# A change to a kernel

A Trainium2 kernel in raw Bass. Each change is traced through the code before it is run; then its result is given, and at the end why.

## The inputs

From the reference program:

~~~python
D_MODEL = 1024
BATCH = 1
SEQ = 1024
DEPTH = 1
DEC_BATCH = 8
DEC_SEQ = 16
PAST_LEN = 128
CHUNK = 64
WINDOW = 128
W_CHUNKS = WINDOW // CHUNK
HEAD_DIM = 64
N_HEADS = D_MODEL // HEAD_DIM
N_KV_HEADS = 4
GROUP = N_HEADS // N_KV_HEADS
Q_DIM = N_HEADS * HEAD_DIM
KV_DIM = N_KV_HEADS * HEAD_DIM
D_CONV = D_MODEL
CONV_W = 3
D_FF = ((8 * D_MODEL // 3 + 255) // 256) * 256
EPS = 1e-6
NEG_INF = -1e30
SCALE = HEAD_DIM ** -0.5
SPLITS = list(np.cumsum([D_CONV, D_CONV, D_CONV, Q_DIM, KV_DIM, KV_DIM, D_MODEL]))
IN_COLS = 3 * D_CONV + Q_DIM + 2 * KV_DIM + 2 * D_MODEL
kernel_name = "hybrid_shortconv_swa_sink_stream_step"
_drawn_inputs = setup_inputs
def setup_inputs(seed: int = 0) -> dict:
    key = jax.random.key(seed)
    ks = jax.random.split(key, 18)
    f32 = jnp.float32
    cache_len = min(WINDOW, PAST_LEN)
    nrm = lambda k, shape, s: jax.random.normal(k, shape, f32) * s
    return {
        "x_prompt": nrm(ks[0], (BATCH, SEQ, D_MODEL), 1.0),
        "x_sample": nrm(ks[1], (DEC_BATCH, DEC_SEQ, D_MODEL), 1.0),
        "state_conv": nrm(ks[2], (DEPTH, DEC_BATCH, CONV_W - 1, D_CONV), 1.0),
        "cache_k": nrm(ks[3], (DEPTH, DEC_BATCH, cache_len, N_KV_HEADS, HEAD_DIM), 1.0),
        "cache_v": nrm(ks[4], (DEPTH, DEC_BATCH, cache_len, N_KV_HEADS, HEAD_DIM), 1.0),
        "norm_mix_w": 1.0 + nrm(ks[5], (DEPTH, D_MODEL), 0.02),
        "w_in": nrm(ks[6], (DEPTH, D_MODEL, IN_COLS), D_MODEL ** -0.5),
        "conv_w": nrm(ks[7], (DEPTH, CONV_W, D_CONV), CONV_W ** -0.5),
        "q_norm_w": 1.0 + nrm(ks[8], (DEPTH, HEAD_DIM), 0.02),
        "k_norm_w": 1.0 + nrm(ks[9], (DEPTH, HEAD_DIM), 0.02),
        "sinks": nrm(ks[10], (DEPTH, N_HEADS), 0.5),
        "w_out": nrm(ks[11], (DEPTH, D_MODEL, D_MODEL), D_MODEL ** -0.5),
        "norm_ffn_w": 1.0 + nrm(ks[12], (DEPTH, D_MODEL), 0.02),
        "w_gate": nrm(ks[13], (DEPTH, D_MODEL, D_FF), D_MODEL ** -0.5),
        "w_up": nrm(ks[14], (DEPTH, D_MODEL, D_FF), D_MODEL ** -0.5),
        "w_down": nrm(ks[15], (DEPTH, D_FF, D_MODEL), D_FF ** -0.5),
    }
def setup_inputs(seed=0):
    import zlib
    import numpy as np
    out = dict(_drawn_inputs(seed))
    spreads = {}
    factors = {'q_norm_w': 8.0, 'sinks': 64.0, 'norm_ffn_w': 4.287}
    for name, (base, spread) in spreads.items():
        noise = np.random.default_rng([zlib.crc32(name.encode()), seed]).standard_normal(out[name].shape)
        drawn = base * np.exp(spread * noise) if base else spread * noise
        out[name] = __import__('jax').numpy.asarray(drawn.astype(out[name].dtype))
    for name, factor in factors.items():
        out[name] = (out[name] * factor).astype(out[name].dtype)
    return out
~~~

## The kernel

This version passes the check below. Parts that the changes do not touch are left out, as marked.

~~~python
from contextlib import ExitStack
import numpy as np
import concourse.bass as bass
from concourse import mybir
F32, F32R, BF16 = mybir.dt.float32, mybir.dt.float32r, mybir.dt.bfloat16
ALU = mybir.AluOpType
ACT = mybir.ActivationFunctionType
AX_X = mybir.AxisListType.X
P = 128
D = 1024
SEQ = 1024
DEC_B, DEC_T = 8, 16
TOK = SEQ + DEC_B * DEC_T
NT = TOK // P
NG = 3
G = TOK // NG
KT = D // P
HD = 64
NH, NKV = D // HD, 4
NV = NKV * HD
D_FF = 2816
FC = 256
NCH = D_FF // FC
EPS = 1e-6
NEG = -1e30
# ... lines 26 to 31 left out
UW = UP0 + DEC_B * (2 + DEC_T)
# ... lines 33 to 40 left out
STEPS = 8
SLOTS = 3 * STEPS
PASSES = ((0, 0), (0, 1), (1, 0))
DU = 5
# ... lines 45 to 49 left out
TILE_COL = {0: 0, 2: P, 1: 2 * P, 3: 3 * P, 4: 0, 6: P, 8: 2 * P, 5: 3 * P, 7: 4 * P}
SECOND = (((2 * P, 0, 2 * P),), ((3 * P, 0, 2 * P), (2 * P + HD, 2 * P, HD)))
MIX = ((0, 1, 0, P), (2, 3, P, P), (4, 5, 0, P), (6, 7, P, P), (8, 8, 2 * P, HD))
# ... lines 53 to 88 left out
def build(nc, io):
    ctx = ExitStack()
    with ctx:
        def sb(name, shape, dt=F32):
            return ctx.enter_context(nc.sbuf_tensor(name, shape, dt))
        def sem(name):
            return ctx.enter_context(nc.semaphore(name))
        def overlay(name, nbytes, *groups):
            out = []
            for group in groups:
                with ExitStack() as inner:
                    out.append([inner.enter_context(nc.sbuf_tensor(n, s, d)) for n, s, d in group])
            ctx.enter_context(nc.sbuf_tensor(name, [P, nbytes // 4], F32))
            return out
        (xs, xc, [_, xc_f]) = overlay(
            "xs_space", 2 * KT * TOK * 4,
            [("x_hi", [P, KT, TOK], F32R), ("x_lo", [P, KT, TOK], F32R)],
            [("xc_hi", [P, 7, 4, 320], F32R), ("xc_lo", [P, 7, 4, 320], F32R)],
            [("xc_pad", [P, 7, 4, 320], F32), ("xc_full", [P, 7, 4, 320], F32)])
        ([O], [xn_f, wbc_f, raw_f0, raw_f1, ring_o]) = overlay(
            "o_space", KT * TOK * 4,
# ... lines 110 to 136 stand in the diff
        ([raw0, raw1, w_hi0, w_lo0, w_hi1, w_lo1], [ring_w, h_act0, h_act1], [_, _, gate0, _, gate1],
         [_, junk]) = overlay(
            "w_space", 6 * SLAB * 4,
            [("w_raw0", [P, SLAB], F32), ("w_raw1", [P, SLAB], F32), ("w_hi0", [P, SLAB], F32R), ("w_lo0", [P, SLAB], F32R),
             ("w_hi1", [P, SLAB], F32R), ("w_lo1", [P, SLAB], F32R)],
            [("ring_w", [P, 1, 2, 512], F32R), ("h_act0", [P, 2, 2, 640], F32R), ("h_act1", [P, 2, 2, 640], F32R)],
# ... lines 143 to 149 left out
        u2_f = sb("u2", [P, 320])
        ident = sb("ident", [P, P])
        ones2 = sb("ones2", [P, 2])
        ones1 = sb("ones1", [P, 1])
        tails = sb("tails", [P, KT, 2 + 2 * DEC_B])
        stT = sb("stT", [P, DEC_B, 2, KT])
        cwT = sb("cwT", [P, 3, KT])
        qnw = sb("qnw", [P, 1])
        knw = sb("knw", [P, 1])
        eps = sb("eps", [P, 1])
        sinkb = sb("sinkb", [P, NH])
        sinkS = sb("sinkS", [P, 2])
        neghalf = sb("neghalf", [P, 9])
        ss = sb("ss", [P, NT])
        sd = sb("sd", [P, NT])
# ... lines 165 to 177 stand in the diff
        cache_in = [sem("cache_in0"), sem("cache_in1")]
        wbc_in = sem("wbc_in")
        consts_made = sem("consts_made")
        w_hi, w_lo = sem("w_hi_ready"), sem("w_lo_ready")
        sq_done, sd_done, rms_done, xn_ready = sem("sq_done"), sem("sd_done"), sem("rms_done"), sem("xn_ready")
        xw_ready = sem("xw_ready")
# ... lines 184 to 190 left out
        pads_done, masks_done = sem("pads_done"), sem("masks_done")
        qs_staged, sq_staged, k_step = sem("qs_staged"), sem("sq_staged"), sem("k_step")
        qk_staged, v_staged = sem("qk_staged"), sem("v_staged")
        s0_done, s0_used, rs_ready = sem("s0_done"), sem("s0_used"), sem("rs_ready")
        s1_done, s2_done, s3_done = sem("scores_done"), sem("probsT_done"), sem("pv_done")
        soft_done, exp_done, p_ready = sem("soft_done"), sem("exp_done"), sem("p_ready")
        pt_ready, o_done = sem("pt_ready"), sem("o_done")
# ... lines 198 to 220 left out
        cache_k = io["cache_k"][0].rearrange("b n h d -> b n (h d)")
        cache_v = io["cache_v"][0].rearrange("b n h d -> b n (h d)")
# ... lines 223 to 256 left out
        def mix_cols(buf, i, first, count):
            _, _, off, w = MIX[i]
# ... lines 259 to 263 left out
        def _(sp):
            def load(slab, halves_of):
                if not (isinstance(slab.n, int) and slab.n < 2):
                    sp.wait_ge(w_lo, slab.n - 1)
                for dst, src in halves_of:
                    sp.dma_start(dst, src).then_inc(raw_in[slab.slot], 16)
            def cols(slab, w, c0):
                dst = raw[slab.slot][:, :].rearrange("p (k c) -> p k c", k=KT)
                load(slab, [(dst[:, h:h + 4, :], w[:, h:h + 4, bass.ds(c0, P)]) for h in (0, 4)])
            def x_tile(t):
                sp.dma_start(X[:, t, :], xp[t] if t < NT - 1 else xsm).then_inc(x_in[t], 16)
# ... lines 275 to 279 left out
            sp.dma_start(wbc_p[:, :], io["norm_mix_w"][0].partition_broadcast(P)).then_inc(wbc_in, 16)
# ... lines 281 to 287 left out
            with sp.Fori(0, 2) as i:
                for j in range(4):
                    slab = Slab(Q_SLAB + j, 4, i)
                    dst = raw[slab.slot][:, :].rearrange("p (k s c) -> p k s c", k=KT, s=2)
                    load(slab, [(dst[:, :, h, :], w_q[:, :, bass.ds(i, 1), h, j, :].rearrange("p k a d -> p k (a d)"))
                                for h in range(2)])
            def pair_loads(i):
                for jj in range(2):
                    for c, off in enumerate((H_OFF, C_OFF, B_OFF, GC_OFF)):
                        cols(Slab(PAIR_SLAB + 4 * jj + c, 10, i), w_in, off + (2 * i + jj) * P)
                for jj in range(2):
                    cols(Slab(PAIR_SLAB + 8 + jj, 10, i), w_in, GA_OFF + (2 * i + jj) * P)
            with sp.Fori(0, 2) as i:
                pair_loads(i)
            with sp.Fori(2, 4) as i:
                pair_loads(i)
            def rows(slab, w, k0, hf):
                load(slab, [(raw[slab.slot][:, k * 512:(k + 1) * 512],
# ... lines 306 to 312 stand in the diff
            for c in range(4):
                for hf in range(2):
                    rows(Slab(OUT_SLAB + 2 * c + hf), w_out, 2 * c, hf)
            sp.wait_ge(m_lo, 4)
            sp.dma_start(wbc_f[:, :], io["norm_ffn_w"][0].partition_broadcast(P)).then_inc(wbc_in, 16)
            def raw_is_free(r):
                if r >= 2:
                    sp.wait_ge(f_lo, SLOT0[r - 1])
            def load_pair(p, c, m):
# ... lines 322 to 324 left out
                for k in range(0, KT, 2):
                    dst = raw_f[r % 2][:, k * FC:(k + 2) * FC].rearrange("p (k c) -> p k c", k=2)
                    sp.dma_start(dst, w[:, k:k + 2, c * FC:(c + 1) * FC]).then_inc(f_raw[r % 2], 16)
# ... lines 328 to 335 left out
            def store_rows(p):
                row0 = ROW0[down_unit(p, NCH - 1)]
                for hf in range(2):
                    for n, t in enumerate(PASS_TILES[p]):
                        sp.wait_ge(y_free, row0 + len(PASS_TILES[p]) * hf + n + 1)
                        dst = yp[t] if t < NT - 1 else ysm
                        sp.dma_start(dst[:, hf * 512:(hf + 1) * 512], X[:, t, hf * 512:(hf + 1) * 512]).then_inc(y_out, 16)
# ... lines 343 to 352 left out
            sp.wait_ge(y_out, 16 * 2 * NT)
        @block.gpsimd
        def _(gp):
            gp.memset(ident[:, :], 0.0).then_inc(consts_made, 1)
            gp.wait_ge(consts_made, 1)
            gp.affine_select(out=ident[:, :], in_=ident[:, :], compare_op=ALU.not_equal, fill=1.0, base=0,
                             pattern=[[-1, P]], channel_multiplier=1).then_inc(consts_made, 1)
            gp.memset(eps[:, :], EPS).then_inc(consts_made, 1)
            gp.memset(blockones[:, :], 0.0).then_inc(consts_made, 1)
# ... lines 362 to 365 left out
            for s in range(2):
                half = slice(HD * s, HD * (s + 1))
                gp.memset(blockones[half, half], 1.0).then_inc(consts_made, 1)
                gp.memset(ones2[half, s:s + 1], 1.0).then_inc(consts_made, 1)
# ... lines 370 to 377 left out
            for s in range(2):
                gp.dma_start(qnw[HD * s:HD * (s + 1), :], io["q_norm_w"].rearrange("a d -> d a")).then_inc(const_in, 16)
                gp.dma_start(knw[HD * s:HD * (s + 1), :], io["k_norm_w"].rearrange("a d -> d a")).then_inc(const_in, 16)
            gp.dma_start(sinkb[:, :], io["sinks"][0].partition_broadcast(P)).then_inc(const_in, 16)
            sink_rows = io["sinks"][0].rearrange("(a r) -> r a", a=2)
            for r in range(8):
                gp.dma_start(sinkS[DEC_T * r:DEC_T * (r + 1), :], sink_rows[r].partition_broadcast(DEC_T),
                             allow_slow_non_contiguous=True).then_inc(const_in, 16)
            split_lo(Slab(2))
            gp.wait_ge(norm_lo, 2 * NT)
            gp.memset(V[:, 0, :], 0.0).then_inc(pads_done, 1)
            for a in range(2):
# ... lines 390 to 412 stand in the diff
            gp.dma_start(io["new_v_prompt"][0, 0].rearrange("n h d -> n (h d)"), V[:, NT - 1, :]).then_inc(small_out, 16)
            gp.dma_start(io["new_v_sample"][0].rearrange("b n h d -> (b n) (h d)"), V[:, NT, :]).then_inc(small_out, 16)
            with gp.Fori(0, 2) as i:
                for j in range(4):
                    split_lo(Slab(Q_SLAB + j + 1, 4, i))
            def stage(i, t):
                par, q = t % 2, STEPS * i + t
# ... lines 420 to 424 left out
                blocks = bass.ds(4 * i, 4)
                q_t = O[:, blocks, t * P:(t + 1) * P]
# ... lines 427 to 429 left out
                for s in range(2):
                    own = ones2[:, s:s + 1].broadcast_to([P, 4 * DEC_T]).rearrange("p (h c) -> p h c", h=4)
                    gp.tensor_tensor(qs[:, par, s, :, :], q_s, own, ALU.mult).then_inc(qs_staged, 1)
                gp.wait_ge(qs_staged, 2 * q + 2)
                q_bd = qs[:, par, :, :, :].rearrange("p s h c -> p (s h c)")
                gp.tensor_tensor(sqs[:, :, :, :].rearrange("p s h c -> p (s h c)"), q_bd, q_bd, ALU.mult)\
                    .then_inc(sq_staged, 1)
                for dst in (k_hi[:, par, :], k_full[:, :]):
                    ins = gp.tensor_tensor(dst, kT[:, bass.ds(i, 1), t * P:(t + 2) * P].rearrange("p a k -> p (a k)"),
                                           qnw[:, :].broadcast_to([P, 2 * P]), ALU.mult)
                ins.then_inc(k_step, 1)
                if t >= 1:
                    gp.wait_ge(s1_done, 3 * (q - 1) + 2)
                gp.wait_ge(k_step, q + 1)
                gp.tensor_tensor(k_lo[:, :], k_full[:, :], k_hi[:, par, :].bitcast(F32), ALU.subtract)
                gp.tensor_tensor(q_lo[:, :, :], q_t, q_hi[:, par, :, :].bitcast(F32), ALU.subtract).then_inc(qk_staged, 1)
                gp.wait_ge(s0_used, q + 1)
                gp.tensor_tensor(rs[:, par, :], ms[:, par, :], neghalf[:, :], ALU.pow).then_inc(rs_ready, 1)
# ... lines 448 to 454 stand in the diff
            gp.wait_ge(pads_done, 3)
            gp.wait_ge(const_in, 16 * 15)
            gp.wait_ge(consts_made, 11)
            with gp.Fori(0, 2) as i:
                stage(i, 0)
                for t in range(STEPS):
                    split_lo(Slab(PAIR_SLAB + t + 1, 10, i))
                    if t + 1 < STEPS:
                        stage(i, t + 1)
                for jj in range(2):
                    split_lo(Slab(PAIR_SLAB + 9 + jj, 10, i))
# ... lines 466 to 498 left out
        def _(act):
            def split_hi(slab, *free):
# ... lines 501 to 503 left out
                act.activation(ws[slab.slot][0][:, :], raw[slab.slot][:, :], ACT.Copy).then_inc(w_hi, 1)
            def norm_squares(ph, t):
# ... lines 506 to 511 left out
                act.activation(scratch, X[:, t, :], ACT.Square, accum_out=ss[:, t:t + 1]).then_inc(sq_done, 1)
            def norm_roots(ph, t0, t1):
                act.wait_ge(sq_done, (NT + 6) * ph + t1 + 1)
                act.activation(sd[:, t0:t1], ss[:, t0:t1], ACT.Sqrt, bias=eps[:, :], scale=1.0 / D).then_inc(sd_done, t1 - t0)
# ... lines 516 to 518 left out
            def norm_hi_part(t):
                for h in range(2):
                    idx = 2 * t + h
                    act.wait_ge(nT_done, idx + 1)
                    src = banks[:, norm_bank(t, h), :].rearrange("p (k c) -> p k c", k=4)
                    act.activation(xs[0][:, 4 * h:4 * h + 4, t * P:(t + 1) * P], src, ACT.Copy).then_inc(norm_hi, 1)
# ... lines 525 to 529 left out
            def v_rows(t):
                act.wait_ge(v_ready, t + 1)
                act.activation(V[:, 1 + t, :], banks[:, t % DU, 0:NV], ACT.Copy).then_inc(v_done, 1)
# ... lines 533 to 545 left out
            def k_root(w):
# ... lines 547 to 549 left out
                act.activation(kr[:, w % 3, :], banks[:, 3 + w % 2, 0:G], ACT.Sqrt, bias=eps[:, :],
                               scale=1.0 / HD).then_inc(k_sd, 1)
            for w in range(6):
                g = w % 3
                act.wait_ge(gemm_ready, w + 1)
                if w >= 2:
                    act.wait_ge(k_ms, w - 1)
                act.activation(S[:, w % 2, :], banks[:, g, 0:G], ACT.Square).then_inc(sq_done, 1)
                k_root(w)
# ... lines 559 to 566 stand in the diff
                for j in range(4):
                    split_hi(Slab(Q_SLAB + j + 1, 4, i), "f", Q_FEAT + 4 * i + j - 1)
                    for g in range(NG):
                        act.wait_ge(gemm_ready, 3 * (Q_FEAT + 4 * i + j) + g + 1)
                        act.activation(O[:, bass.ds(4 * i + j, 1), g * G:(g + 1) * G].rearrange("p a c -> p (a c)"),
                                       banks[:, g, 0:G], ACT.Copy).then_inc(bank_free[g], 1)
            act.wait_ge(kout_done, 1)
            act.dma_start(io["new_k_prompt"][0, 0].rearrange("n h d -> n (h d)"), kout[:, 0, :]).then_inc(kstore_out, 16)
            act.dma_start(io["new_k_sample"][0].rearrange("b n h d -> (b n) (h d)"), kout[:, 1, :])\
                .then_inc(kstore_out, 16)
            def out_attention(i, t, u):
                z = SLOTS * i + 3 * t + u
                act.wait_ge(s3_done, z + 1)
                if u < 2:
# ... lines 581 to 603 stand in the diff
                bank = banks[:, g, 0:G]
                jj, kind = (c // 4, c % 4) if c < 8 else (c - 8, 4)
                if kind == 0:
                    act.wait_ge(gemm_ready, 3 * f + g + 1)
                    act.wait_ge(kstore_out, 32)
                    act.wait_ge(merged, 6 * i + 1)
                    act.activation(A[:, jj, g * G:(g + 1) * G], bank, ACT.Copy).then_inc(bank_free[g], 1)
                elif kind >= 3:
                    e = 12 * i + (3 * jj if kind == 3 else 6 + 3 * jj) + g
                    act.wait_ge(gemm_ready, 3 * f + g + 1)
                    slot = (3 * jj + g) % 2
                    if c > 3 or g > 1:
                        act.wait_ge(sg_used, e - 1)
                    act.activation(S[:, slot, :], bank, ACT.Tanh, scale=0.5).then_inc(bank_free[g], 1)
# ... lines 618 to 635 left out
            def merged_hi(c):
# ... lines 637 to 641 left out
                act.activation(acts[c % 2][:, :, 0, :], O[:, 2 * c:2 * c + 2, :], ACT.Copy).then_inc(m_hi, 1)
# ... lines 643 to 655 left out
            def slot_hi(n):
# ... lines 657 to 673 left out
                act.activation(slot_view(n, 0), slot_source(n), ACT.Copy).then_inc(f_hi, 1)
            def mix_hi(i):
                t0, t1, _, _ = MIX[i]
                act.wait_ge(tr_done, 2 * (t1 + 1))
                for x, name in ((B11, "B11"), (B21, "B21"), (B22, "B22")):
                    act.activation(mix_cols(xc_f, i, x, 1), mix_block(i, name), ACT.Copy).then_inc(xc_copy, 1)
                act.wait_ge(xc_copy, 3 * i + 3)
                act.activation(mix_cols(xc[0], i, 0, 3), mix_cols(xc_f, i, 0, 3), ACT.Copy).then_inc(xc_hi, 1)
# ... lines 682 to 702 left out
            def pair(p, c, m):
# ... lines 704 to 720 left out
                else:
                    act.wait_ge(c11_done, q + 1)
                    act.wait_ge(h_mul, 3 * (ci + 1))
                    act.activation(h_act[ci % 2][:, 0, :, 0:2 * nb], g[:, :, 0:2 * nb], ACT.Copy).then_inc(h_hi, 1)
# ... lines 725 to 746 left out
        def _(dve):
            def norm_scale(ph, t):
# ... lines 749 to 751 left out
                dve.reciprocal(rms[:, t:t + 1], sd[:, t:t + 1]).then_inc(rms_done, 1)
# ... lines 753 to 757 left out
                dve.scalar_tensor_tensor(out=xn[:, t % 2, :], in0=X[:, t, :], scalar=rms[:, t:t + 1], in1=wbc[:, :],
                                         op0=ALU.mult, op1=ALU.mult).then_inc(xn_ready, 1)
            def norm_lo_part(t):
                for h in range(2):
                    idx = 2 * t + h
                    dve.wait_ge(norm_hi, idx + 1)
                    src = banks[:, norm_bank(t, h), :].rearrange("p (k c) -> p k c", k=4)
                    where = (slice(None), slice(4 * h, 4 * h + 4), slice(t * P, (t + 1) * P))
                    dve.tensor_tensor(xs[1][where], src, xs[0][where].bitcast(F32), ALU.subtract).then_inc(norm_lo, 1)
# ... lines 767 to 774 left out
            for w in range(6):
                a, g = divmod(w, 3)
                dve.wait_ge(k_sd, w + 1)
                dve.reciprocal(kr[:, w % 3, :], kr[:, w % 3, :]).then_inc(k_rs, 1)
                dve.wait_ge(k_rs, w + 1)
                dve.scalar_tensor_tensor(out=kT[:, a, P + g * G:P + (g + 1) * G], in0=banks[:, g, 0:G], scalar=knw[:, :],
                                         in1=kr[:, w % 3, :], op0=ALU.mult, op1=ALU.mult).then_inc(bank_free[g], 1)
# ... lines 782 to 787 left out
            def after_s0(i, t):
                q, par = STEPS * i + t, t % 2
                dve.wait_ge(s0_done, q + 1)
                dve.tensor_scalar(ms[:, par, :], banks[:, 7, 0:9], HD * EPS, None, ALU.add)
                dve.tensor_scalar(ks[:, par, :], banks[:, 7, P:2 * P], qnw[:, :], None, ALU.mult).then_inc(s0_used, 1)
            def out_transposed(i, t, u):
                z = SLOTS * i + 3 * t + u
                dve.wait_ge(s2_done, z + 1)
                n = 4 * P if u < 2 else P
                dst = PT[:, :, :, :].rearrange("p k h q -> p k (h q)")[:, :, 0:n]
                dve.tensor_copy(dst, banks[:, 5:7, 0:n]).then_inc(pt_ready, 1)
            def softmax_bias(i, t, u):
                z, par = SLOTS * i + 3 * t + u, t % 2
                n = 4 if u < 2 else 1
# ... lines 802 to 829 stand in the diff
            def sample_view(buf, off):
                return buf[:, UP0:UW].rearrange("p (b c) -> p b c", b=DEC_B)[:, :, off:off + DEC_T]
            def sample_cols(a):
                return a[:, SEQ:TOK].rearrange("p (b c) -> p b c", b=DEC_B)
            def conv(i, jj, g):
                lo, hi = u_parts(g)
                base = 18 * i + 3 * (3 * jj + g)
                dve.wait_ge(bank_free[g], PAIR_FEAT + 10 * i + 4 * jj + 2)
                for k in range(3):
                    w = cwT[:, k, bass.ds(2 * i + jj, 1)]
                    if k:
                        dve.wait_ge(conv_step, base + k)
                    parts = [(A[:, jj, lo:hi], U[:, lo + k:hi + k])]
                    if g == 2:
                        parts.append((sample_cols(A[:, jj, :]), sample_view(U, k)))
                    for y, src in parts:
                        if k == 0:
                            ins = dve.tensor_scalar(y, src, w, None, ALU.mult)
                        else:
                            ins = dve.scalar_tensor_tensor(out=y, in0=src, scalar=w, in1=y, op0=ALU.mult, op1=ALU.add)
                    ins.then_inc(conv_step, 1)
                if g == 2:
                    j = bass.ds(2 * i + jj, 1)
                    dve.tensor_copy(tails[:, j, 0:2].rearrange("p a r -> p (a r)"), U[:, UP0 - 2:UP0])
                    dve.tensor_copy(tails[:, j, 2:].rearrange("p a (b r) -> p (a b) r", r=2),
                                    sample_view(U, 2)[:, :, DEC_T - 2:DEC_T]).then_inc(tail_step, 1)
            def unit(i, c, g):
                f = PAIR_FEAT + 10 * i + c
                bank = banks[:, g, 0:G]
                jj, kind = (c // 4, c % 4) if c < 8 else (c - 8, 4)
                a = A[:, jj, g * G:(g + 1) * G]
                if kind == 1:
# ... lines 862 to 867 left out
                    ins = dve.tensor_tensor(U[:, 2 + lo:2 + hi], bank[:, 0:hi - lo], A[:, jj, lo:hi], ALU.mult)
                    if g == 2:
                        ins = dve.tensor_tensor(sample_view(U, 2),
                                                bank[:, hi - lo:G].rearrange("p (b c) -> p b c", b=DEC_B),
                                                sample_cols(A[:, jj, :]), ALU.mult)
                    ins.then_inc(bank_free[g], 1)
                elif kind == 2:
                    dve.wait_ge(gemm_ready, 3 * f + g + 1)
                    dve.wait_ge(conv_step, 18 * i + 9 * (jj + 1))
                    dve.tensor_tensor(a, bank, a, ALU.mult).then_inc(bank_free[g], 1)
                elif kind == 3:
                    dve.wait_ge(bank_free[g], f + 1)
                    dve.scalar_tensor_tensor(out=a, in0=S[:, (3 * jj + g) % 2, :], scalar=1.0, in1=a, op0=ALU.add,
                                             op1=ALU.mult).then_inc(sg_used, 1)
                elif kind == 4:
# ... lines 883 to 885 left out
                    dve.wait_ge(o_done, SLOTS * min2(i))
                    dve.scalar_tensor_tensor(out=o, in0=S[:, (3 * jj + g) % 2, :], scalar=1.0, in1=o, op0=ALU.add,
                                             op1=ALU.mult).then_inc(sg_used, 1)
                    dve.wait_ge(sg_used, e + 1)
                    dve.tensor_tensor(o, o, a, ALU.add).then_inc(merged, 1)
# ... lines 891 to 894 left out
            dve.memset(U[:, 0:2], 0.0).then_inc(merged, 1)
# ... lines 896 to 991 left out
            def pair(p, c, m):
# ... lines 993 to 1002 left out
                if m == 0:
# ... lines 1004 to 1007 left out
                    for at, src, w in SECOND[p]:
                        ins = dve.tensor_tensor(g[:, 0, at:at + w], banks[:, 3, src:src + w], u2[:, src:src + w], ALU.add)
# ... lines 1010 to 1016 left out
                for at, src, w in SECOND[p]:
                    ins = dve.tensor_tensor(g[:, 1, at:at + w], u3[:, src:src + w], g[:, 1, at:at + w], ALU.mult)
# ... lines 1019 to 1025 left out
                for at, src, w in SECOND[p]:
                    ins = dve.tensor_tensor(g[:, 0, at:at + w], tmp[:, src:src + w], g[:, 0, at:at + w], ALU.mult)
# ... lines 1028 to 1091 left out
        def _(pe):
            def feature_unit(slot, free, g, hooks={}, bank=None):
# ... lines 1094 to 1096 left out
                for kt in range(KT):
                    if kt in hooks:
                        hooks[kt]()
                    for n, (w, x) in enumerate(PASSES):
                        mm = pe.matmul(banks[:, bank, 0:G], ws[slot][w][:, kt * P:(kt + 1) * P],
                                       xs[x][:, kt, g * G:(g + 1) * G],
                                       start=(kt == 0 and n == 0), stop=(kt == KT - 1 and n == 2))
                mm.then_inc(gemm_ready, 1)
            def norm_transpose(t):
                pe.wait_ge(xn_ready, t + 1)
                for h in range(2):
# ... lines 1108 to 1110 left out
                    for k in range(4):
                        kt = 4 * h + k
                        mm = pe.transpose(banks[:, norm_bank(t, h), k * P:(k + 1) * P],
                                          xn_p[:, t % 2, kt * P:(kt + 1) * P], ident[:, :])
                    mm.then_inc(nT_done, 1)
            pe.wait_ge(consts_made, 11)
            def v_unit(t, half):
                for k in range(KT // 2):
                    for n, (w, x) in enumerate(PASSES):
                        mm = pe.matmul(banks[:, t % DU, 0:NV], xs[x][:, 4 * half + k, t * P:(t + 1) * P],
# ... lines 1121 to 1133 left out
            for t in range(NT):
# ... lines 1135 to 1139 left out
                mm = v_unit(t, 0)
# ... lines 1141 to 1144 left out
                elif t == NT - 1:
                    mm.then_inc(v_half_used, 1)
# ... lines 1147 to 1165 left out
            pe.transpose(banks[:, 5, P:P + 24], rows_cw, ident[0:24, 0:24]).then_inc(smallT, 1)
            for t in range(2):
                for a in range(2):
                    mm = pe.transpose(banks[:, 6, (2 * t + a) * P:(2 * t + a + 1) * P],
                                      kT[:, a, (NT - 1 + t) * P:(NT + t) * P], ident[:, :])
            mm.then_inc(kt_ready, 1)
# ... lines 1172 to 1178 stand in the diff
                    pe.matmul(banks[:, 7, 2 * h:2 * h + 2], sqst[:, h, :], ones2[:, :], start=True, stop=True)
                pe.matmul(banks[:, 7, 8:9], sqs[:, :, :, :].rearrange("p s h c -> p (s h c)"), ones1[:, :],
                          start=True, stop=True)
                pe.transpose(banks[:, 7, P:2 * P], ck[:, par, :], ident[:, :]).then_inc(s0_done, 1)
            def s1(i, t, u):
                z, par = SLOTS * i + 3 * t + u, t % 2
                if 3 * t + u:
                    pe.wait_ge(exp_done, z)
# ... lines 1187 to 1199 stand in the diff
                        for n, (q_part, k_part) in enumerate(((q_hi[:, par, b, :], k_hi[:, par, :]),
                                                              (q_hi[:, par, b, :], k_lo[:, :]),
                                                              (q_lo[:, b, :], k_hi[:, par, :]))):
                            for s in range(2):
                                half = slice(HD * s, HD * (s + 1))
                                mm = pe.matmul(scores[:, 2 * s + jj, :], q_part[half], k_part[half],
                                               start=False, stop=(jj == 1 and n == 2), skip_group_check=True)
                else:
# ... lines 1208 to 1214 stand in the diff
                                       qs[:, par, :, :, :].rearrange("p s h c -> p (s h c)"), keys,
                                       start=False, stop=(k == 1), skip_group_check=True)
                mm.then_inc(s1_done, 1)
            def s2(i, t, u):
                z = SLOTS * i + 3 * t + u
                pe.wait_ge(p_ready, z + 1)
                for k in range(2):
                    for h in range(4 if u < 2 else 1):
                        mm = pe.transpose(banks[:, 5 + k, h * P:(h + 1) * P], Pb[:, (3 * t + u) % 2, h, k * P:(k + 1) * P],
                                          ident[:, :])
                mm.then_inc(s2_done, 1)
            def s3(i, t, u, s0_before=None):
                z, par = SLOTS * i + 3 * t + u, t % 2
                pe.wait_ge(v_staged, STEPS * i + t + 1)
                pe.wait_ge(pt_ready, z + 1)
                if 3 * t + u:
                    pe.wait_ge(o_done, z)
                if s0_before is not None:
                    pe.wait_ge(s0_used, STEPS * i + s0_before + 1)
                if u < 2:
                    for s in range(2):
                        for k in range(2):
                            for e in range(2):
                                mm = pe.matmul(banks[HD * e:HD * (e + 1), 7, s * P:(s + 1) * P],
# ... lines 1239 to 1253 stand in the diff
                    f = PAIR_FEAT + 10 * i + t
                    for u in range(3):
                        before = None if 3 * t + u == 0 else ((t, u - 1) if u else (t - 1, 2))
                        s1(i, t, u)
                        def middle():
                            if before is not None:
                                s2(i, *before)
                            if u == 2 and t + 1 < STEPS:
# ... lines 1262 to 1281 left out
            for h in range(2):
                pe.wait_ge(bank_free[h], OUT_FEAT)
                for k in range(4):
                    mm = pe.transpose(banks[0:2 + 2 * DEC_B, h, k * P:(k + 1) * P], tails[:, 4 * h + k, :], ident[:, :])
                mm.then_inc(tailsT, 1)
            def row_unit(bank, slot, act_slot, t):
                for k in range(2):
                    for n, (w, x) in enumerate(PASSES):
                        mm = pe.matmul(banks[:, bank, :], acts[act_slot][:, k, x, t * P:(t + 1) * P],
                                       ws[slot][w][:, k * 512:(k + 1) * 512],
                                       start=(k == 0 and n == 0), stop=(k == 1 and n == 2))
                mm.then_inc(d_ready, 1)
# ... lines 1294 to 1306 left out
            def mix_transposes(i):
# ... lines 1308 to 1315 left out
                for t in sorted({t0, t1}):
                    pe.wait_ge(xn_ready, NT + t + 1)
                    for h in range(2):
                        for k in range(4):
                            kt = 4 * h + k
                            mm = pe.transpose(banks[:, 2 * (t - t0) + h, k * P:(k + 1) * P],
                                              xn_f[:, t % 2, kt * P:(kt + 1) * P], ident[:, :])
                        mm.then_inc(tr_done, 1)
# ... lines 1324 to 1332 left out
            def product(p, q, n, j, start):
                pe.wait_ge(f_lo, n + 1)
                nb, bank = HALF[p], BANK_OF_PROD[j]
                for k in range(4):
                    for z, (w, x) in enumerate(PASSES):
                        mm = pe.matmul(banks[:, bank, 0:nb], ring(n)[:, w, k * P:(k + 1) * P],
# ... lines 1339 to 1364 left out
            def down(p, c, between={}):
# ... lines 1366 to 1368 left out
                for hf in range(2):
                    pe.wait_ge(f_lo, SLOT0[r] + 2 * hf + 2)
                    for z, t in enumerate(tiles):
# ... lines 1372 to 1374 left out
                        for k in range(2):
                            for o, (w, x) in enumerate(PASSES):
                                rows = h_act[ci % 2][:, x, k, TILE_COL[t]:TILE_COL[t] + P]
                                mm = pe.matmul(banks[:, 4 + n % 4, :], rows, ring(SLOT0[r] + 2 * hf + k)[:, w, :],
# ... lines 1379 to 1398 left out
def kernel(**inputs):
# ... lines 1400 to 1403 left out
    for name in _INS:
        a = np.ascontiguousarray(inputs[name])
        arrays[f"in_{name}"] = a
        io[name] = nc.dram_tensor(f"in_{name}", a.shape, mybir.dt.from_np(a.dtype), kind="ExternalInput").ap()
    for name, shape in _OUTS:
        io[name] = nc.dram_tensor(f"out_{name}", shape, F32, kind="ExternalOutput").ap()
# ... lines 1410 to 1412 left out
~~~

## The check

Each version is built for the chip and then run in the instruction-level simulator with its race detector on. The run must end, and the outputs must be finite and agree with the reference within bounds. A version can fail by a data race, a semaphore race, a deadlock, NaN or inf, wrong values, a read of memory that it has not written, or a refusal by the build. The simulator fills memory that was never written with NaN and refuses most reads of bytes that still belong to an earlier tile.

## Change 1, to the kernel above

~~~diff
--- before.py
+++ after.py
@@ -110,27 +110,27 @@
             [("O", [P, KT, TOK], F32)],
             [("xn_f", [P, 2, D], F32), ("wbc_f", [P, D], F32), ("raw_f0", [P, 2048], F32), ("raw_f1", [P, 2048], F32),
              ("ring_o", [P, 2, 2, 512], F32R)])
-        ([X], [V, kT, q_hi, k_hi, vst, ck, cv, ks, ksmp, vsmp, qs, mask, window, halves, ones_row]) = overlay(
+        ([X], [V, kT, q_hi, k_hi, vst, ck, cv, ks, vsmp, qs, mask, window]) = overlay(
             "x_space", NT * D * 4,
             [("X", [P, NT, D], F32)],
             [("V", [P, NT + 1, NKV * HD], F32), ("kT", [P, 2, P + TOK], F32),
              ("q_hi", [P, 2, 4, P], F32R), ("k_hi", [P, 2, 2 * P], F32R), ("v_stage", [P, 2, 2, P], F32),
-             ("cache_k_rows", [P, 2, P], F32), ("cache_v_rows", [P, 2, P], F32), ("cache_kT", [P, 2, P], F32),
-             ("sample_kT", [P, P], F32), ("sample_v", [P, P], F32), ("q_sample", [P, 2, 2, 4, DEC_T], F32),
-             ("mask", [2, 3, 2 * P], BF16), ("window", [1, 2 * P - DEC_T], BF16),
-             ("halves", [2, P], BF16), ("ones_row", [1, P], BF16)])
+             ("cache_k_rows", [P, 2, P], F32), ("cache_v_twice", [P, 2, 2, 2, HD], F32),
+             ("cache_kT", [P, 2, P], F32), ("sample_v_twice", [P, 2, 2, HD], F32), ("q_sample", [P, 2, 2, 4, DEC_T], F32),
+             ("mask", [P, 3, 2 * P], BF16), ("window", [P, 2 * P - DEC_T], BF16)])
         act_bytes = 2 * 2 * TOK * 4
-        ([xn_p, scratch_p, wbc_p, blockones], [Pb, PT, sqst, sqs, q_lo, k_lo], [act0], [S_f, ring_s, p1_f]) = overlay(
+        ([xn_p, scratch_p, wbc_p, blockones], [Pb, PT, sqst, sqs, q_lo, k_lo, ksmp], [act0], [S_f, ring_s, p1_f]) = overlay(
             "act0_space", act_bytes,
             [("xn_p", [P, 2, D], F32), ("scratch_p", [P, D], F32), ("wbc_p", [P, D], F32), ("blockones", [P, P], F32)],
             [("probs", [P, 2, 4, 2 * P], F32), ("probsT", [P, 2, 4, P], F32), ("q_sq", [P, 4, P], F32),
              ("q_sample_sq", [P, 2, 4, DEC_T], F32),
-             ("q_lo", [P, 4, P], F32R), ("k_lo", [P, 2 * P], F32R)],
+             ("q_lo", [P, 4, P], F32R), ("k_lo", [P, 2 * P], F32R), ("sample_kT", [P, P], F32)],
             [("act0", [P, 2, 2, TOK], F32R)],
             [("w_sums", [P, 2, 3, 512], F32), ("ring_s", [P, 1, 2, 512], F32R), ("prod1", [P, 320], F32)])
-        ([A, U, S, k_full], [act1], [ring_a, u3_f]) = overlay(
+        ([A, U, S, k_full, halves], [act1], [ring_a, u3_f]) = overlay(
             "act1_space", act_bytes,
-            [("branch", [P, 2, TOK], F32), ("u", [P, UW], F32), ("gate", [P, 2, G], F32), ("k_full", [P, 2 * P], F32)],
+            [("branch", [P, 2, TOK], F32), ("u", [P, UW], F32), ("gate", [P, 2, G], F32), ("k_full", [P, 2 * P], F32),
+             ("halves", [P, P], BF16)],
             [("act1", [P, 2, 2, TOK], F32R)],
             [("ring_a", [P, 4, 2, 512], F32R), ("u3", [P, 320], F32)])
         acts = [act0, act1]
@@ -165,13 +165,14 @@
         rms = sb("rms", [P, NT])
         ms = sb("ms", [P, 2, 9])
         rs = sb("rs", [P, 2, 9])
-        soft = sb("soft", [P, 9, 4])
+        soft = sb("soft", [P, 3, 4])
         kr = A[:, 0, :].rearrange("p (r g) -> p r g", r=NG)
         kout = A[:, 1, 0:4 * P].rearrange("p (t c) -> p t c", t=2)
         rows_st, rows_cw = A[:, 1, 4 * P:5 * P], A[0:24, 1, 5 * P:6 * P]
         tout = U[0:2 + 2 * DEC_B, 0:D]
         banks = ctx.enter_context(nc.psum_tensor("banks", [P, 8, 512], F32))
         scores = banks[:, 3:5, :].rearrange("p b (h k) -> p (b h) k", k=2 * P)
+        stats = banks[:, 7, 2 * P:2 * P + 6 * 4].rearrange("p (k h) -> p k h", h=4)
         const_in = sem("const_in")
         x_in = [sem(f"x_in{t}") for t in range(NT)]
         raw_in = [sem("raw_in0"), sem("raw_in1")]
@@ -306,7 +307,7 @@
                              w[:, bass.ds(k0 + k, 1), hf * 512:(hf + 1) * 512].rearrange("p a c -> p (a c)"))
                             for k in range(2)])
             sp.wait_ge(o_done, 2 * SLOTS)
-            sp.wait_ge(cache_in[0], 32 * (STEPS + 1))
+            sp.wait_ge(cache_in[0], 48 * (STEPS + 1))
             sp.wait_ge(small_out, 32)
             for t in range(NT):
                 x_tile(t)
@@ -390,23 +391,28 @@
                 gp.memset(kT[:, a, 0:P], 0.0).then_inc(pads_done, 1)
             gp.memset(mask[:, :, :], 0.0).then_inc(masks_done, 1)
             gp.memset(halves[:, :], 1.0).then_inc(masks_done, 1)
-            gp.memset(ones_row[:, :], 1.0).then_inc(masks_done, 1)
-            gp.memset(window[:, :], NEG).then_inc(masks_done, 1)
-            gp.wait_ge(masks_done, 4)
-            for v in (1, 2):
-                gp.affine_select(out=mask[:, v, :], in_=mask[:, v, :], compare_op=ALU.is_ge, fill=NEG, base=0,
-                                 pattern=[[1, 2 * P]], channel_multiplier=-HD).then_inc(masks_done, 1)
-            gp.affine_select(out=mask[:, 0, :], in_=mask[:, 0, :], compare_op=ALU.is_ge, fill=NEG, base=-P,
-                             pattern=[[1, 2 * P]], channel_multiplier=0).then_inc(masks_done, 1)
-            gp.affine_select(out=halves[:, :], in_=halves[:, :], compare_op=ALU.is_ge, fill=0.0, base=0,
-                             pattern=[[1, P]], channel_multiplier=-HD).then_inc(masks_done, 1)
-            gp.memset(window[:, P - DEC_T:P], 0.0).then_inc(masks_done, 1)
-            gp.wait_ge(masks_done, 9)
-            for v in range(3):
-                gp.affine_select(out=mask[:, v, :], in_=mask[:, v, :], compare_op=ALU.is_ge, fill=NEG, base=3 * HD - 1,
-                                 pattern=[[-1, 2 * P]], channel_multiplier=HD).then_inc(masks_done, 1)
-            gp.affine_select(out=halves[:, :], in_=halves[:, :], compare_op=ALU.is_ge, fill=0.0, base=HD - 1,
-                             pattern=[[-1, P]], channel_multiplier=HD).then_inc(masks_done, 1)
+            gp.memset(window[:, :], 0.0).then_inc(masks_done, 1)
+            gp.wait_ge(masks_done, 3)
+            gp.memset(window[0:2, 0:P - DEC_T], NEG).then_inc(masks_done, 1)
+            gp.memset(window[0:2, P:2 * P - DEC_T], NEG).then_inc(masks_done, 1)
+            for s in range(2):
+                own = slice(HD * s, HD * (s + 1))
+                for v in (1, 2):
+                    gp.affine_select(out=mask[own, v, :], in_=mask[own, v, :], compare_op=ALU.is_ge, fill=NEG, base=0,
+                                     pattern=[[1, 2 * P]], channel_multiplier=-HD).then_inc(masks_done, 1)
+                gp.affine_select(out=mask[own, 0, :], in_=mask[own, 0, :], compare_op=ALU.is_ge, fill=NEG, base=-P,
+                                 pattern=[[1, 2 * P]], channel_multiplier=0).then_inc(masks_done, 1)
+                gp.affine_select(out=halves[own, :], in_=halves[own, :], compare_op=ALU.is_ge, fill=0.0, base=0,
+                                 pattern=[[1, P]], channel_multiplier=-HD).then_inc(masks_done, 1)
+            gp.wait_ge(masks_done, 13)
+            for s in range(2):
+                own = slice(HD * s, HD * (s + 1))
+                for v in range(3):
+                    gp.affine_select(out=mask[own, v, :], in_=mask[own, v, :], compare_op=ALU.is_ge, fill=NEG, base=3 * HD - 1,
+                                     pattern=[[-1, 2 * P]], channel_multiplier=HD).then_inc(masks_done, 1)
+                gp.affine_select(out=halves[own, :], in_=halves[own, :], compare_op=ALU.is_ge, fill=0.0, base=HD - 1,
+                                 pattern=[[-1, P]], channel_multiplier=HD).then_inc(masks_done, 1)
+            gp.wait_ge(masks_done, 21)
             split_lo(Slab(3))
             split_lo(Slab(4))
             gp.wait_ge(v_done, NT)
@@ -448,7 +454,8 @@
                 if t == 0:
                     gp.tensor_tensor(ksmp[:, :], kT[:, bass.ds(i, 1), SEQ + P:SEQ + 2 * P].rearrange("p a k -> p (a k)"),
                                      qnw[:, :].broadcast_to([P, P]), ALU.mult)
-                    gp.tensor_copy(vsmp[:, :], V[:, NT, bass.ds(i * P, P)])
+                    gp.tensor_copy(vsmp[:, :, :, :], V[:, NT, bass.ds(i * P, P)].rearrange("p (s a d) -> p s a d", s=2, a=1)
+                                   .broadcast_to([P, 2, 2, HD]))
                 gp.tensor_copy(vst[:, par, :, :], V[:, t:t + 2, bass.ds(i * P, P)]).then_inc(v_staged, 1)
             for g in range(NG):
                 gp.wait_ge(bank_free[g], Q_FEAT + 4)
@@ -559,8 +566,10 @@
                 if w == 2:
                     split_hi(Slab(4), "f", 0)
             def cache_loads(i, t):
-                for cache, dst in ((cache_k, ck), (cache_v, cv)):
-                    act.dma_start(dst[:, t % 2, :], cache[t][:, bass.ds(i * P, P)]).then_inc(cache_in[t % 2], 16)
+                act.dma_start(ck[:, t % 2, :], cache_k[t][:, bass.ds(i * P, P)]).then_inc(cache_in[t % 2], 16)
+                for a in range(2):
+                    act.dma_start(cv[:, t % 2, :, a, :], cache_v[t][:, bass.ds(i * P, P)]
+                                  .rearrange("p (s d) -> p s d", s=2)).then_inc(cache_in[t % 2], 16)
             act.wait_ge(norm_lo, 2 * NT)
             cache_loads(0, 0)
             with act.Fori(0, 2) as i:
@@ -581,23 +590,29 @@
                     dst = O[:, bass.ds(4 * i, 4), t * P:(t + 1) * P].rearrange("p (s b) q -> p s b q", s=2)[:, :, u, :]
                     src = banks[:, 7, 0:2 * P].rearrange("p (b q) -> p b q", b=2)
                 else:
-                    dst = O[:, bass.ds(4 * i, 4), SEQ + t * DEC_T:SEQ + (t + 1) * DEC_T]
-                    src = banks[:, 7, 0:4 * DEC_T].rearrange("p (b q) -> p b q", b=4)
+                    for e in range(2):
+                        half = slice(HD * e, HD * (e + 1))
+                        dst = O[half, bass.ds(4 * i, 4), SEQ + t * DEC_T:SEQ + (t + 1) * DEC_T]
+                        src = banks[half, 7, 0:P].rearrange("p (b e q) -> p b e q", e=2, q=DEC_T)[:, :, e, :]
+                        ins = act.activation(dst, src, ACT.Copy, scale=0.5)
+                    ins.then_inc(o_done, 1)
+                    return
                 act.activation(dst, src, ACT.Copy, scale=0.5).then_inc(o_done, 1)
             def exps(i, t, u):
                 z, par = SLOTS * i + 3 * t + u, t % 2
                 p = Pb[:, (3 * t + u) % 2]
                 n = 4 if u < 2 else 1
-                act.wait_ge(soft_done, 7 * z + 5)
+                act.wait_ge(soft_done, 7 * z + 3)
                 for h in range(n):
                     c = 4 * u + 2 * (h % 2) + h // 2 if u < 2 else 8
                     scale = rs[:, par, c:c + 1]
-                    act.activation(p[:, h, :], scores[:, h, :], ACT.Exp, bias=soft[:, 3, h:h + 1], scale=scale,
-                                   accum_out=soft[:, 5, h:h + 1])
-                act.activation(soft[:, 6, 0:n], soft[:, 4, 0:n], ACT.Exp).then_inc(exp_done, 1)
+                    act.activation(p[:, h, :], scores[:, h, :], ACT.Exp, bias=soft[:, 2, h:h + 1], scale=scale,
+                                   accum_out=soft[:, 0, h:h + 1])
+                act.wait_ge(soft_done, 7 * z + 5)
+                act.activation(stats[:, 4, 0:n], stats[:, 3, 0:n], ACT.Exp).then_inc(exp_done, 1)
                 act.wait_ge(soft_done, 7 * z + 7)
                 for h in range(n):
-                    ins = act.activation(p[:, h, :], p[:, h, :], ACT.Copy, scale=soft[:, 8, h:h + 1])
+                    ins = act.activation(p[:, h, :], p[:, h, :], ACT.Copy, scale=soft[:, 1, h:h + 1])
                 ins.then_inc(p_ready, 1)
             def unit(i, c, g):
                 f = PAIR_FEAT + 10 * i + c
@@ -802,28 +817,29 @@
                 if u < 2:
                     r = rs[:, par, 4 * u:4 * u + 4].rearrange("p (j s) -> p s j", s=2)
                     sink = sinkb[:, bass.ds(8 * i, 8)].rearrange("p (s j) -> p s j", s=2)[:, :, 2 * u:2 * u + 2]
-                    st = [soft[:, k, 0:4].rearrange("p (s j) -> p s j", s=2) for k in range(9)]
+                    st = [stats[:, k, 0:4].rearrange("p (j s) -> p s j", s=2) for k in range(4)]
+                    bias = soft[:, 2, 0:4].rearrange("p (j s) -> p s j", s=2)
                 else:
                     r, sink = rs[:, par, 8:9], sinkS[:, bass.ds(i, 1)]
-                    st = [soft[:, k, 0:1] for k in range(9)]
+                    st, bias = [stats[:, k, 0:1] for k in range(4)], soft[:, 2, 0:1]
                 dve.wait_ge(s1_done, z + 1)
-                dve.tensor_reduce(soft[:, 0, 0:n], scores[:, 0:n, :], AX_X, ALU.max).then_inc(soft_done, 1)
+                dve.tensor_reduce(stats[:, 0, 0:n], scores[:, 0:n, :], AX_X, ALU.max, negate=True).then_inc(soft_done, 1)
                 dve.wait_ge(rs_ready, STEPS * i + t + 1)
                 dve.wait_ge(soft_done, 7 * z + 1)
                 dve.tensor_tensor(st[1], st[0], r, ALU.mult).then_inc(soft_done, 1)
                 dve.wait_ge(soft_done, 7 * z + 2)
-                dve.tensor_tensor(st[2], st[1], sink, ALU.max).then_inc(soft_done, 1)
-                dve.wait_ge(soft_done, 7 * z + 3)
-                dve.tensor_scalar(soft[:, 3, 0:n], soft[:, 2, 0:n], -1.0, None, ALU.mult).then_inc(soft_done, 1)
+                dve.scalar_tensor_tensor(out=bias, in0=sink, scalar=-1.0, in1=st[1], op0=ALU.mult, op1=ALU.min)\
+                    .then_inc(soft_done, 1)
+                dve.tensor_tensor(st[2], st[1], sink, ALU.add).then_inc(soft_done, 1)
                 dve.wait_ge(soft_done, 7 * z + 4)
-                dve.tensor_tensor(st[4], st[3], sink, ALU.add).then_inc(soft_done, 1)
+                dve.tensor_scalar(st[3], st[2], 0.0, None, ALU.min).then_inc(soft_done, 1)
             def denominator(i, t, u):
                 z = SLOTS * i + 3 * t + u
                 n = 4 if u < 2 else 1
                 dve.wait_ge(exp_done, z + 1)
-                dve.tensor_tensor(soft[:, 7, 0:n], soft[:, 5, 0:n], soft[:, 6, 0:n], ALU.add).then_inc(soft_done, 1)
+                dve.tensor_tensor(stats[:, 5, 0:n], stats[:, 4, 0:n], soft[:, 0, 0:n], ALU.add).then_inc(soft_done, 1)
                 dve.wait_ge(soft_done, 7 * z + 6)
-                dve.reciprocal(soft[:, 8, 0:n], soft[:, 7, 0:n]).then_inc(soft_done, 1)
+                dve.reciprocal(soft[:, 1, 0:n], stats[:, 5, 0:n]).then_inc(soft_done, 1)
             def u_parts(g):
                 lo, hi = g * G, min((g + 1) * G, SEQ)
                 return lo, hi
@@ -1172,7 +1188,7 @@
             def s0(i, t):
                 q, par = STEPS * i + t, t % 2
                 pe.wait_ge(sq_staged, q + 1)
-                pe.wait_ge(cache_in[par], 32 * (4 * i + t // 2 + 1))
+                pe.wait_ge(cache_in[par], 48 * (4 * i + t // 2 + 1))
                 if t:
                     pe.wait_ge(o_done, SLOTS * i + 3 * (t - 1) + 1)
                 for h in range(4):
@@ -1187,13 +1203,14 @@
                 if u < 2:
                     pe.wait_ge(qk_staged, STEPS * i + t + 1)
                     for s in range(2):
+                        own = slice(HD * s, HD * (s + 1))
                         if t:
                             edges = [a.rearrange("p h (c k) -> p h c k", k=HD)[:, :, 0:4:3, :]
-                                     for a in (scores[:, 2 * s:2 * s + 2, :], mask[:, 1:3, :])]
-                            pe.matmul(edges[0], halves[:, :], edges[1], start=True, stop=False, skip_group_check=True)
+                                     for a in (scores[:, 2 * s:2 * s + 2, :], mask[own, 1:3, :])]
+                            pe.matmul(edges[0], halves[own, :], edges[1], start=True, stop=False, skip_group_check=True)
                         else:
                             for jj in range(2):
-                                pe.matmul(scores[:, 2 * s + jj, :], halves[:, :], mask[:, 0, :], start=(jj == 0),
+                                pe.matmul(scores[:, 2 * s + jj, :], halves[own, :], mask[own, 0, :], start=(jj == 0),
                                           stop=False, skip_group_check=True)
                     for jj in range(2):
                         b = 2 * u + jj
@@ -1208,7 +1225,7 @@
                     pe.wait_ge(s0_used, STEPS * i + t + 1)
                     pe.wait_ge(v_staged, STEPS * i + t + 1)
                     off = P - DEC_T - DEC_T * t
-                    pe.matmul(scores[:, 0, P:2 * P], ones_row[:, :], window[:, off:off + P], start=True, stop=False,
+                    pe.matmul(scores[:, 0, P:2 * P], halves[:, :], window[:, off:off + P], start=True, stop=False,
                               skip_group_check=True)
                     for k, keys in enumerate((ks[:, par, :], ksmp[:, :])):
                         mm = pe.matmul(scores[:, 0, k * P:(k + 1) * P],
@@ -1239,15 +1256,13 @@
                                                vst[:, par, k, HD * s:HD * (s + 1)], PT[:, k, 2 * s + e, :],
                                                start=(k == 0), stop=(k == 1))
                 else:
-                    for e in range(2):
-                        half = slice(HD * e, HD * (e + 1))
-                        for s in range(2):
-                            out = banks[half, 7, 2 * DEC_T * s:2 * DEC_T * (s + 1)]
-                            for k, v in enumerate((cv[:, par, :], vsmp[:, :])):
-                                rows = PT[:, k, 0, :].rearrange("p (s h c) -> p s h c", s=2, h=4)[:, s, e:e + 3:2, :]
-                                mm = pe.matmul(out, v[:, HD * s:HD * (s + 1)], rows, start=(k == 0), stop=(k == 1))
+                    for s in range(2):
+                        for k, v in enumerate((cv[:, par, s, :, :], vsmp[:, s, :, :])):
+                            twice = v.rearrange("p a d -> p (a d)")
+                            mm = pe.matmul(banks[:, 7, HD * s:HD * (s + 1)], twice, PT[:, k, 0, HD * s:HD * (s + 1)],
+                                           start=(k == 0), stop=(k == 1))
                 mm.then_inc(s3_done, 1)
-            pe.wait_ge(masks_done, 13)
+            pe.wait_ge(masks_done, 21)
             with pe.Fori(0, 2) as i:
                 s0(i, 0)
                 for t in range(STEPS):
~~~

### Trace

1. Hunks in order.
 - Overlays: `vsmp` and `cv` double in width, `mask` and `window` go to 128 partitions, `ones_row` disappears, `ksmp` moves to act0 space, and `halves` moves to act1 space as `[P, P]`.
 - `soft` shrinks to `[P, 3, 4]`. `stats` is new, in PSUM bank 7, columns 256 to 279.
 - SP: the wait on `cache_in[0]` becomes 48 per step.
 - Pool: the masks are rebuilt per 64-partition half, and `masks_done` ends at 21.
 - Pool: `vsmp` is a broadcast copy.
 - ACT: `cache_loads` issues three DMAs; `out_attention` for u=2 drains per half; `exps` uses the new rows.
 - DVE: `softmax_bias` and `denominator` are rewritten over `stats` and `soft`.
 - PE: `s0` waits for 48s, the mask matmuls use `own`, the window matmul uses `halves`, and the sample PV product is 128 partitions wide.

2. Space. x_space is 9·1024·4 = 36864 bytes. V 10240, kT 10240, q_hi 4096, k_hi 2048, vst 2048, ck 1024, cv 2048, ks 1024, vsmp 1024, qs 1024, mask 1536 and window 480 total 36832, which fits. act0: 8192+4096+2048+512+2048+1024+512 = 18432, exactly `act_bytes`. act1: 9216 + UW·4 + 3072 + 1024 + 256, where UW·4 is roughly 4.7 KB if UP0 is near 1026. UP0's line is left out, but the sum lands near 18.2 KB of 18432.

3. Does `ksmp` overwrite a live buffer? Its bytes are 17920 to 18431 of act0 space. The first group there ends at 8192+4096+4096+512 = 16896, so neither `wbc_p` nor `blockones` is touched. `act0` takes the bytes at the later merge, as it does those of `probs`.

4. Mask counts. Three memsets give 3; two window memsets and 2·4 selects give 13; 2·4 more give 21. The waits read 3, 13 and 21, and PE waits for 21. `halves` row 0 and row 64 keep columns 0-63, rows 1 and 65 keep 64-127, and every other row is 0. Unused mask rows hold a finite -1e30 or 0, so their products are 0. In the window matmul, only rows 0 and 1 of `window` are nonzero, so each query column gets NEG once. Values agree with the old two-row form.

5. Cache semaphores. Each step adds 3·16 = 48 to `cache_in[t % 2]`; `s0` waits for 48·(4i + t//2 + 1), so 48 at t=0, 96 at t=2 and 240 at i=1, t=0. All three loads must land. This matches.

6. Sample PV. For each s, `twice` is 128 columns (two copies of 64), the moving operand is 64 columns, and the output is `banks[:, 7, 64s:64s+64]`. Column order is (s, h, c). The drain views 0:128 as `(b e q)`, so head h = 2·(b%2)+e of group s lands in half e, block b: the same place as before. `o_done` rises once, on the second of two in-order ACT instructions.

7. Operand legality of the statistics. `tensor_tensor(st[1], st[0], r)` has one PSUM input; `scalar_tensor_tensor` takes `sink` (SBUF) and `st[1]` (PSUM); the denominator adds `stats` row 4 to `soft` row 0. None has two PSUM tensor inputs, and all writes are fp32. The Trainium skill's PSUM page permits this: at most one tensor input from PSUM per VectorE instruction, and 4-byte writes.

8. Counting `soft_done`: reduce 7z+1, product 7z+2, bias 7z+3, add 7z+4, min 7z+5, then 6 and 7 in `denominator`. ACT waits 7z+3 before the exponentials that read the bias, 7z+5 before reading row 3, and 7z+7 before the scale. Is row reuse ordered? `softmax_bias(z+1)` waits `s1_done` z+2, and `s1(z+1)` waits `exp_done` z+1, which follows ACT's reads of `soft` row 2 and `stats` row 3. This closes.

9. Arithmetic. Row 0 is -max, row 1 is -max·r = -m, the bias is min(-sink, -m) = -max(sink, m), row 2 is sink - m, and row 3 is min(sink - m, 0) = sink - max(sink, m). The algebra is right element by element, provided that the elements line up.

10. Do they line up for u < 2? Scores are written to `scores[:, 2 * s + jj, :]`, so h = 2s + j. The reduce writes `stats[:, 0, 0:n]` flat, in h order. `r` is viewed `"p (j s) -> p s j"` over columns 4u + 2j + s, and `sink` as [s, j]. The old statistics view was `"p (s j) -> p s j"`, placing [s, j] at 2s + j. The new `st` and `bias` views use `"p (j s) -> p s j"`, placing [s, j] at 2j + s.
 - h=0 and h=3 are unaffected.
 - At flat 1 the max belongs to s=0, j=1, but the view calls it s=1, j=0, so it meets column 4u+1 of `rs` and the sink of s=1, j=0.
 - At flat 2 the max of s=1, j=0 meets the `rs` column and sink of s=0, j=1.

11. Does any consumer undo the swap? `exps` takes `scores[:, h, :]`, `bias=soft[:, 2, h:h + 1]` and `c = 4 * u + 2 * (h % 2) + h // 2`, so h is still 2s + j. For h=1 the scale is column 4u+2 (s=0, j=1), while its bias came from column 4u+1. PT is read at `2 * s + e`, again the old order. Nothing compensates.

12. Effect on the numbers. A softmax without a sink cancels a wrong shift, but row 3 holds the other head's sink. The denominator becomes the sum of exp(score) plus exp(wrong sink), relative to the shift. `sinks` has factor 64 on 0.5, a spread of 32, so for heads at h=1 and h=2 the sink weight can go from near 0 to near 1. Half the prompt heads are affected, at t=0 through 7 and both i. The sample path (n=1) is not affected.

13. Finite? The exponent can exceed 0 by at most max·(r - r'), some fraction of a score of moderate size, since q and k are RMS-normalised. fp32 exp needs about 88 to overflow, and the denominator keeps a positive term. Values most likely stay finite.

14. Bank 7. `s0(t+1)`, run in `middle` at u=2, writes bank 7 after waiting only on `sq_staged`, `cache_in` and `o_done`, while DVE's `softmax_bias(t, 2)` may be writing columns 256 up. The bytes are disjoint, but the Trainium skill's PSUM page says that two engines in one bank and quadrant collide at any address. The printed lines order neither first; the DVE and ACT sequence and the rest of `middle` are left out. This is a possible conflict depending on timing, not one shown certain.

15. Weighing. The swapped view in step 10 is wrong on every schedule and reaches the prompt output through the large sinks. The bank 7 overlap is the rival, possible but schedule-dependent. An overflow is unlikely. The forecast is a run that ends with finite but wrong prompt values.

Verdict before the run: it gives wrong values (chance of passing: 4 in 100).

### Result

The version failed with a data race.

~~~text
PsumBankConflict: PSUM bank conflict (core 0): PE WRITE(banks) and the earlier Activation WRITE(banks) both use PSUM bank 7, partitions 0-31, and nothing orders them: the earlier instruction is Activation instruction #119 and engine PE is only synchronized with Activation instructions through #110.
Prior Instruction I-2701 : ACT Activation wait:S[soft_done]>=R[Activation_tmp_2698] out=[dt.float32@banks_set+3856:[[4096, 128], [1, 4]]] in=[dt.float32@banks_set+3852:[[4096, 128], [1, 4]], 0, 1, 0] func=ActivationFunctionType.Exp  update:S[exp_done]++1
Current Instruction I-10295 :  PE Matmult wait:S[s0_used]>=R[PE_tmp_10171] out=[dt.float32@banks_set+3584:[[4096, 64], [1, 128]]] in=[dt.float32@probsT_set:[[1024, 128], [1, 128]], dt.float32@v_stage_set:[[512, 128], [1, 64]]] start_tensor_calc=True stop_tensor_calc=False tile_size=(128, 64) tile_position=(0, 0) 
~~~

## Trying a fix

The message sets a PE write against an earlier Activation write in bank 7. The Activation reads element 3852 and writes 3856: 7·512 + 256 + 12 and + 16, so `stats` rows 3 and 4 in `exps`. The PE Matmult writes 128 columns from 3584 on 64 partitions, reading `probsT` and `v_stage`: the prompt PV product of `s3`. Step 14 named the bank but another pair. `s3` waits for `pt_ready`, `o_done` and `s0_used` of earlier work, none of which follows this `exp_done`. The line that sets it off is `stats = banks[:, 7, ...]`. Disjoint columns do not help. A repair must keep the statistics out of PSUM, since scores, transposes and products use the other banks: rows 3 to 8 of `soft` restore its old size. Step 10's swapped `st` and `bias` views need `(s j)` too.

~~~diff
--- before.py
+++ after.py
@@ -166,5 +166,5 @@
         ms = sb("ms", [P, 2, 9])
         rs = sb("rs", [P, 2, 9])
-        soft = sb("soft", [P, 3, 4])
+        soft = sb("soft", [P, 9, 4])
         kr = A[:, 0, :].rearrange("p (r g) -> p r g", r=NG)
         kout = A[:, 1, 0:4 * P].rearrange("p (t c) -> p t c", t=2)
@@ -173,5 +173,5 @@
         banks = ctx.enter_context(nc.psum_tensor("banks", [P, 8, 512], F32))
         scores = banks[:, 3:5, :].rearrange("p b (h k) -> p (b h) k", k=2 * P)
-        stats = banks[:, 7, 2 * P:2 * P + 6 * 4].rearrange("p (k h) -> p k h", h=4)
+        stats = soft[:, 3:9, :]
         const_in = sem("const_in")
         x_in = [sem(f"x_in{t}") for t in range(NT)]
@@ -818,6 +818,6 @@
                     r = rs[:, par, 4 * u:4 * u + 4].rearrange("p (j s) -> p s j", s=2)
                     sink = sinkb[:, bass.ds(8 * i, 8)].rearrange("p (s j) -> p s j", s=2)[:, :, 2 * u:2 * u + 2]
-                    st = [stats[:, k, 0:4].rearrange("p (j s) -> p s j", s=2) for k in range(4)]
-                    bias = soft[:, 2, 0:4].rearrange("p (j s) -> p s j", s=2)
+                    st = [stats[:, k, 0:4].rearrange("p (s j) -> p s j", s=2) for k in range(4)]
+                    bias = soft[:, 2, 0:4].rearrange("p (s j) -> p s j", s=2)
                 else:
                     r, sink = rs[:, par, 8:9], sinkS[:, bass.ds(i, 1)]
~~~

With `stats` in SBUF, DVE and ACT no longer touch bank 7 for the statistics, so neither `s3` nor `s0` can meet them there. `soft` returns to 144 bytes per partition, the size that fitted before. The counts of `soft_done` and `exp_done` already order each row's reuse. The `(s j)` views make flat position 2s + j agree with `scores`, `rs` and the sinks. The remaining risk is a hidden fault in the widened sample path or in left-out lines. Chance of passing: 86 in 100.

The patched version passed the check.

The run confirms that the patched version passes, with the statistics in SBUF and both views in `(s j)` order; it was not run on a chip. Moving the rows cures the bank conflict with no added wait. It is not the only possible repair, as the "must" above has it: waits that order every such pair of accesses to bank 7 would also meet the rule. It gives up the statistics' place in PSUM and the smaller `soft`, and keeps the rest of the change. The view hunk was not tested alone, so the run does not show by itself what the swap would have done.

## Why change 1 failed

The rule comes from the Trainium skill's PSUM page: accesses by two engines to one bank and quadrant must be ordered, even when their columns are disjoint. Before the change every row of the statistics lay in SBUF, so the waits of `s3` had no statistics access in bank 7 to cover.

The views that the patch also mends fall under a second rule: a view must place element [s, j] where its producer put it, at 2s + j.

A run on a chip can go wrong too: the PSUM page says that such a pair, when the two accesses overlap in time, raises `PSUM_COLLISION` and that a colliding ScalarE write is mostly dropped.

The trace in hindsight. Step 14 came closest, but it tested only `s0` against DVE and closed with "a possible conflict depending on timing". It never set `s3` against ACT's `act.activation(stats[:, 4, 0:n], ...)`; step 8 checked only the counts and row reuse, and step 7 only operand legality. Listing the waits printed in `s3` beside `pe.wait_ge(exp_done, z)` in `s1` and `p_ready` in `s2` shows none that orders `s3` against the next slot's `exps`. Step 15 then ranked the wrong values first, although a check with a race detector stops at an unordered pair before any output is compared.

The head swap of steps 10 and 11 recounts correctly: the `"p (j s) -> p s j"` view disagrees with h = 2s + j. It is a real second fault, not run to its result; the patched version does not have it, since it views `st` and `bias` as `"p (s j) -> p s j"`.

Step 13 calls the scores moderate from RMS normalisation alone and leaves out the factor 8 on `q_norm_w`.

To carry over. When small tensors move into a PSUM bank that another engine already reads or writes, list for each engine's access to that bank and quadrant the waits that order it against every other engine's access, across neighbouring pipeline slots, whatever the columns.
